# A change to a kernel

A Trainium2 kernel in Tile. Each change is traced through the code before it is run; then its result is given, and at the end why.

## The inputs

From the reference program:

~~~python
D_MODEL = 1024
BATCH = 1
SEQ = 512
DEPTH = 2
MIX_WIDTH = D_MODEL
S5_WIDTH = MIX_WIDTH // 2
S5_GROUP_DIM = 16
S5_GROUPS = S5_WIDTH // S5_GROUP_DIM
S5_STATE = 64
S5_DT_MIN = 1e-3
S5_DT_MAX = 1e-1
HG_WIDTH = MIX_WIDTH - S5_WIDTH
HG_HEADS = 4
HG_HEAD_DIM = HG_WIDTH // HG_HEADS
GLA_HEADS = 4
GLA_KEY_WIDTH = D_MODEL // 2
GLA_VALUE_WIDTH = D_MODEL
GLA_DK = GLA_KEY_WIDTH // GLA_HEADS
GLA_DV = GLA_VALUE_WIDTH // GLA_HEADS
GLA_GATE_RANK = 16
GLA_GATE_NORM = 16.0
CHUNK = 64
FFN_HIDDEN = -(-8 * D_MODEL // (3 * 256)) * 256
N_EVEN = (DEPTH + 1) // 2
N_ODD = DEPTH // 2
EVEN_IN = S5_WIDTH + 4 * HG_WIDTH
ODD_IN = 2 * GLA_KEY_WIDTH + 2 * GLA_VALUE_WIDTH
N_MOD = 6
EPS = 1e-6
kernel_name = "hybrid_s5_hgrn2_gla_adaln_block"
~~~

The reference program's inputs, by name, type and shape:

~~~text
x: float32 [1, 512, 1024]
c: float32 [1, 1024]
ada_w: float32 [2, 1024, 6144]
ada_b: float32 [2, 6144]
norm_mix_g: float32 [2, 1024]
norm_ffn_g: float32 [2, 1024]
ev_w_in: float32 [1, 1024, 2560]
ev_w_out: float32 [1, 1024, 1024]
s5_lam_re: float32 [1, 32, 64]
s5_lam_im: float32 [1, 32, 64]
s5_b_re: float32 [1, 32, 64, 16]
s5_b_im: float32 [1, 32, 64, 16]
s5_c_re: float32 [1, 32, 16, 64]
s5_c_im: float32 [1, 32, 16, 64]
s5_d: float32 [1, 512]
s5_log_step: float32 [1, 32]
s5_w_glu: float32 [1, 512, 512]
s5_b_glu: float32 [1, 512]
hg_lb_logits: float32 [3, 512]
hg_norm_g: float32 [1, 128]
od_w_in: float32 [1, 1024, 3072]
od_w_a1: float32 [1, 1024, 16]
od_w_a2: float32 [1, 16, 512]
od_b_a: float32 [1, 512]
gla_norm_g: float32 [1, 256]
od_w_out: float32 [1, 1024, 1024]
ffn_w1: float32 [2, 1024, 2816]
ffn_w3: float32 [2, 1024, 2816]
ffn_w2: float32 [2, 2816, 1024]
final_norm_g: float32 [1024]
~~~

## The kernel

This version passes the check below. Parts that the changes do not touch are left out, as marked.

~~~python
import math
from contextlib import ExitStack, nullcontext
import concourse.bass as bass
import concourse.tile as tile
from concourse import mybir
from concourse._compat import with_exitstack
F32 = mybir.dt.float32
F32R = mybir.dt.float32r
U32 = mybir.dt.uint32
U8 = mybir.dt.uint8
I32 = mybir.dt.int32
AF = mybir.ActivationFunctionType
ALU = mybir.AluOpType
AX = mybir.AxisListType
P = 128
D = 1024
T = 512
KT = D // P
NB = T // P
HID = 2816
S5W = 512
EPS = 1e-6
SLOTS = {"n": 4, "X": 4, "sc": 2, "r": 8, "s": 16, "t": 13}
TABLES = {
    AF.Silu: "silu_and_others", AF.Sin: "silu_and_others", AF.Sigmoid: "sigmoid_and_others",
    AF.Exp: "natural_log_exp_and_others", AF.Ln: "natural_log_exp_and_others",
    AF.Gelu_apprx_tanh: "gelu_apprx_tanh_and_others", AF.Sqrt: "sqrt_and_others",
}
TH = (slice(0, T // 2), slice(T // 2, T))
LEVELS = (1, 2, 4, 8, 16, 32, 64)
MAGIC = 12582912.0
TWO_PI = 6.2831850051879883
PI2_A = 6.28125
PI2_B = 0.0019350051879882812
PI2_C = 3.0199e-07
@with_exitstack
def trunk(
    ctx: ExitStack,
    tc: tile.TileContext,
    x, c, ada_w, ada_b, norm_mix_g, norm_ffn_g, ev_w_in, ev_w_out,
    s5_lam_re, s5_lam_im, s5_b_re, s5_b_im, s5_c_re, s5_c_im, s5_d, s5_log_step,
    s5_w_glu, s5_b_glu, hg_lb_logits, hg_norm_g, od_w_in, od_w_a1, od_w_a2, od_b_a,
    gla_norm_g, od_w_out, ffn_w1, ffn_w3, ffn_w2, final_norm_g,
    cst, lmask, out,
):
    nc = tc.nc
    x = x[0]
    out = out[0]
    cp = ctx.enter_context(tc.tile_pool(name="cp", bufs=1))
    wp = ctx.enter_context(tc.tile_pool(name="wp", bufs=3))
    xp = ctx.enter_context(tc.tile_pool(name="xp", bufs=1))
    hp = ctx.enter_context(tc.tile_pool(name="hp", bufs=2))
    tp = ctx.enter_context(tc.tile_pool(name="tp", bufs=1))
    ap = ctx.enter_context(tc.tile_pool(name="ap", bufs=2))
    sp = ctx.enter_context(tc.tile_pool(name="sp", bufs=4))
    pm = ctx.enter_context(tc.tile_pool(name="pm", bufs=4, space=bass.MemoryType.PSUM))
    pa = ctx.enter_context(tc.tile_pool(name="pa", bufs=2, space=bass.MemoryType.PSUM))
    def tt(name, tag, shape=(P, T), dtype=F32):
        return tp.tile(list(shape), dtype, tag=tag, name=name, bufs=SLOTS[tag])
    def sm(name, shape, dtype=F32, bufs=4):
        return sp.tile(list(shape), dtype, name=name, tag=name, bufs=bufs)
    def const(name, shape, dtype=F32):
        return cp.tile(list(shape), dtype, name=name, tag=name)
    def mm_ps(name, shape=(P, T)):
        return pm.tile(list(shape), F32, tag="mm", name=name)
    def ps_a(name, shape=(P, T)):
        return pa.tile(list(shape), F32, tag="a", name=name)
    def ps_b(name, shape=(P, T)):
        return pa.tile(list(shape), F32, tag="b", name=name)
    V, A, G, PE = nc.vector, nc.scalar, nc.gpsimd, nc.tensor
    def act(o, i, f, **kw):
        return A.activation(out=o, in_=i, func=f, **kw)
    table = {"set": None, "last": None}
    order = mybir.DependencyInfo(mybir.DependencyClass.NoSync, mybir.DependencyReason.DATA)
    def tact(o, i, f, **kw):
        def queue(new):
            if table["last"] is not None:
                tc.add_manual_dep(new.ins, table["last"].ins.name, order, reason="table sets in order")
            table["last"] = new
        if table["set"] != TABLES[f]:
            table["set"] = TABLES[f]
            queue(A.preload_act_table_set(TABLES[f]))
        ins = act(o, i, f, **kw)
        queue(ins)
        return ins
    def ttv(e, o, a, b, op):
        e.tensor_tensor(out=o, in0=a, in1=b, op=op)
    def tsv(e, o, a, s1, op0, s2=None, op1=None):
        if s2 is None:
            e.tensor_scalar(out=o, in0=a, scalar1=s1, scalar2=None, op0=op0)
        else:
            e.tensor_scalar(out=o, in0=a, scalar1=s1, scalar2=s2, op0=op0, op1=op1)
    def stt(o, a, s, b, op0, op1):
        V.scalar_tensor_tensor(out=o, in0=a, scalar=s, in1=b, op0=op0, op1=op1)
    cs = const("cs", [P, P + 2])
    nc.sync.dma_start(out=cs, in_=cst[:, 0 : P + 2])
    ident = cs[:, 0:P]
    gpar = cs[:, P : P + 2]
    rows2 = tt("rows2", "n", (32, P))
    nc.sync.dma_start(out=rows2[0:8, :], in_=c.rearrange("o (k p) -> (o k) p", p=P))
    xin = hp.tile([P, NB, D], F32, tag="h", name="xin", bufs=2)
    xtok = [xin[:, b, :] for b in range(NB)]
    for b in range(NB):
        nc.sync.dma_start(out=xtok[b], in_=x[b * P : (b + 1) * P, :])
    rows1 = tt("rows1", "n", (P, P))
    nc.sync.dma_start(out=rows1[0:96, :], in_=ada_b.rearrange("l (k p) -> (l k) p", p=P))
    nc.sync.dma_start(out=rows1[96:112, :], in_=norm_mix_g.rearrange("l (k p) -> (l k) p", p=P))
    nc.sync.dma_start(out=rows1[112:128, :], in_=norm_ffn_g.rearrange("l (k p) -> (l k) p", p=P))
    nc.scalar.dma_start(out=rows2[12:16, :], in_=s5_b_glu.rearrange("o (k p) -> (o k) p", p=P))
    nc.scalar.dma_start(out=rows2[16:28, :], in_=hg_lb_logits.rearrange("o (k p) -> (o k) p", p=P))
# ... lines 111 to 140 left out
    V.tensor_copy(out=cols2, in_=tps[:, 0:32])
    tact(cond, cols2[:, 0:8], AF.Silu)
    tps = ps_a("tps")
    PE.transpose(tps[:, 0:P], rows1, ident)
    V.tensor_copy(out=cols1, in_=tps[:, 0:P])
    def ada_loads():
        for l, pieces in later:
            n = 2 * len(pieces)
            r = P // n
            src = ada_w[l].rearrange("(k z r) n -> k r z n", z=2, r=r)
            for k in range(4 * n):
                wr = wp.tile([P, 2, T], F32, tag="ar", name=f"ar{l}{pieces[0]}{k}", bufs=2)
                for g in range(n):
                    c0 = pieces[g // 2] * D + g % 2 * T
                    nc.sync.dma_start(out=wr[g * r : g * r + r], in_=src[k, :, :, c0 : c0 + T])
                for j in range(2):
                    yield wr[:, j, :]
    def ada_run():
        loads = ada_loads()
        nxt = [next(loads) for _ in range(2)]
        for l, pieces in later:
            n = 2 * len(pieces)
            acc = ap.tile([P, T], F32, tag="acc", name=f"acc{l}{pieces[0]}", bufs=1)
            for k in range(8 * n):
                nxt.append(next(loads, None))
                w, c_ = nxt.pop(0), conds[n][:, k : k + 1]
                if k == 0:
                    ins = V.tensor_scalar(out=acc, in0=w, scalar1=c_, scalar2=None, op0=ALU.mult)
                else:
                    ins = V.scalar_tensor_tensor(out=acc, in0=w, scalar=c_, in1=acc, op0=ALU.mult, op1=ALU.add)
                tc.keep_in_program_order(ins)
                if k + 1 < 8 * n:
                    yield
            fp = ps_b(f"fold{l}{pieces[0]}")[:, 0 : 4 * n]
            for m in range(4):
                ins = PE.matmul(fp[:, m::4], lhsT=acc[:, m * P : (m + 1) * P], rhs=ind[n], start=True, stop=True)
                if m == 0:
                    tc.keep_in_program_order(ins)
            for j, i in enumerate(pieces):
                c0 = i * 8
                ttv(V, mod[:, l, c0 : c0 + 8], fp[:, j * 8 : j * 8 + 8], cols1[:, l * 48 + c0 : l * 48 + c0 + 8], ALU.add)
                if i in (1, 4):
                    g0 = 96 + (i // 4) * 16 + l * 8
                    stt(gsc[:, l * 2 + i // 4, :], mod[:, l, c0 : c0 + 8], 1.0, cols1[:, g0 : g0 + 8], ALU.add, ALU.mult)
                done.add((l, i))
            yield
    later = [(0, (2, 4)), (0, (3,)), (0, (5,)), (1, (1, 0)), (1, (2, 4)), (1, (3, 5))]
    done = {(0, 0), (0, 1)}
    ada = ada_run()
    def ada_steps():
        n, upto = pace
        for _ in range(n):
            if len(done) < 2 + upto:
                next(ada, None)
    def ada_need(*ps):
        while not done.issuperset(ps):
            next(ada)
    pace = [0, 0]
    xT = [xp.tile([P, T], F32, name=f"x{m}", tag=f"x{m}") for m in range(KT)]
    def wraw(src, nk, name, cols=P):
        raw = wp.tile([P, nk, cols], F32, tag="raw", name=f"raw_{name}", bufs=3)
        nc.sync.dma_start(out=raw, in_=src.rearrange("(k p) n -> p k n", p=P))
        return raw
    def wsplit(raw, nk, name, cols=P, e=nc.vector):
        hi = wp.tile([P, nk, cols], F32R, tag="whi", name=f"whi_{name}", bufs=3)
        act(hi, raw, AF.Copy)
        lo = wp.tile([P, nk, cols], F32R, tag="wlo", name=f"wlo_{name}", bufs=3)
        ttv(e, lo, raw, hi.bitcast(F32), ALU.subtract)
        return hi, lo
    def wload(src, nk, name, cols=P):
        w = wsplit(wraw(src, nk, name, cols), nk, name, cols)
        ada_steps()
        return w
    def split(e, src, name, th, tl):
        hi = tt(f"hi_{name}", th, dtype=F32R)
        lo = tt(f"lo_{name}", tl, dtype=F32R)
        act(hi, src, AF.Copy)
        ttv(e, lo, src, hi.bitcast(F32), ALU.subtract)
        return hi, lo
    def blocks(w, cols=slice(0, P)):
        return [tuple(z[:, k, cols] for z in w) for k in range(w[0].shape[1])]
    def proj(ps, ws, acts, ts=slice(0, T), ks=None):
        n = len(ws)
        for i, ((hi, lo), (ah, al)) in enumerate(zip(ws, acts, strict=True)):
            if ks and i not in ks:
                continue
            PE.matmul(ps, lhsT=hi, rhs=ah[:, ts], start=(i == 0), stop=False)
            PE.matmul(ps, lhsT=hi, rhs=al[:, ts], start=False, stop=False)
            ins = PE.matmul(ps, lhsT=lo, rhs=ah[:, ts], start=False, stop=(i == n - 1))
        return ins
    def proj_halves(todo, acts):
        for ts in TH:
            for ps, ws in todo:
                proj(ps[:, ts], ws, acts, ts)
    def proj_tok(src, acts, name):
        half = KT // 2
        ws = [wload(src[i * half * P : (i + 1) * half * P, :], half, f"{name}{i}", 2 * P) for i in range(2)]
        res = []
        for b0 in range(0, NB, 2):
            ps = mm_ps(f"{name}{b0}", (P, 2, 2 * P))
            for i in range(2):
                o = ps[:, i, :]
                s = slice((b0 + i) * P, (b0 + i + 1) * P)
                for k in range(KT):
                    ah, al = acts[k]
                    hi, lo = (z[:, k % half, :] for z in ws[k // half])
                    PE.matmul(o, lhsT=ah[:, s], rhs=hi, start=(k == 0), stop=False)
                    PE.matmul(o, lhsT=ah[:, s], rhs=lo, start=False, stop=False)
                    PE.matmul(o, lhsT=al[:, s], rhs=hi, start=False, stop=(k == KT - 1))
            res.append(ps)
        return res
    eps = const("eps", [P, 1])
    G.memset(eps, EPS)
    def inv_rms(name, ss, n, table=True):
        rs, t, v = (sm(f"{name}{i}", ss.shape) for i in ("rs", "nt", "nv"))
        if table:
            tact(rs, ss, AF.Sqrt, scale=1.0 / n, bias=eps)
        tsv(V, v, ss, 1.0 / n, ALU.mult, EPS, ALU.add)
        if table:
            V.reciprocal(out=rs, in_=rs)
        else:
            tsv(V, t.bitcast(I32), v.bitcast(I32), 1, ALU.logical_shift_right)
            tsv(V, rs.bitcast(I32), t.bitcast(I32), -1.0, ALU.mult, float(0x5F3759DF), ALU.add)
        for _ in range(1 if table else 3):
            ttv(V, t, rs, rs, ALU.mult)
            stt(t, t, -0.5, v, ALU.mult, ALU.mult)
            stt(rs, t, 1.5, rs, ALU.add, ALU.mult)
        return rs
    def norm_stats(name, z):
        ts, nb, pst, tag = TH[z], NB // 2, (ps_a, ps_b)[z], "nX"[z]
        sums = tt(f"na_{name}", tag, (P, 2, T // 2))
        for m in range(KT):
            sq = sums[:, m] if m < 2 else tt(f"nsq_{name}{m}", tag, (P, T // 2))
            act(sq, xT[m][:, ts], AF.Square)
            if 1 < m < KT - 1:
                i = int(m not in (2, 4))
                ttv(V if i and not z else G, sums[:, i], sums[:, i], sq, ALU.add)
        parts = [sums[:, 0], sums[:, 1], sq]
        ps = pst(f"nst_{name}", (P, nb + 1, P))
        rb, st = ps[:, 0:nb, :], ps[:, nb, 0:nb]
        for i, q in enumerate(parts):
            for b in range(nb):
                PE.matmul(st, lhsT=q[:, b * P : (b + 1) * P], rhs=eb[:, b, 0:nb],
# ... lines 284 to 290 left out
    def norm_parts(name):
        hh = hp.tile([P, KT, T], F32R, tag="h", name=f"hhi_{name}", bufs=2)
        hl = hp.tile([P, KT, T], F32R, tag="h", name=f"hlo_{name}", bufs=2)
        return [(hh[:, m, :], hl[:, m, :]) for m in range(KT)]
    def norm_out(xn, parts, q, l, base, m):
        hh, hl = parts[m]
        gain, shift = gsc[:, q, m : m + 1], mod[:, l, base + m : base + m + 1]
        act(hh, xn, AF.Identity, scale=gain, bias=shift)
        t = tt(f"ht{l}{m}", "t")
        stt(t, xn, gain, hh.bitcast(F32), ALU.mult, ALU.subtract)
        tsv(V, hl, t, shift, ALU.add)
    def norm_mod(q, l, base, name, parts, z):
        ada_need((l, base // 8), (l, base // 8 + 1))
        rb = norm_stats(f"{name}{z}", z)
        ts = TH[z]
        for m in range(KT):
            hh, hl = (i[:, ts] for i in parts[m])
            shift = mod[:, l, base + m : base + m + 1]
            hf = tt(f"hf_{name}{z}{m}", "nX"[z], (P, T // 2))
            stt(hf, rb, gsc[:, q, m : m + 1], xT[m][:, ts], ALU.mult, ALU.mult)
            act(hh, hf, AF.Identity, bias=shift)
            stt(hl, hf, shift, hh.bitcast(F32), ALU.add, ALU.subtract)
    def ada_first_loads(half):
        tags = iter("s" * 15 + "n")
        ws = []
        for k in range(KT):
            for i in (1, 0):
                w = tt(f"ar0{i}{half}{k}", next(tags))
                nc.sync.dma_start(out=w, in_=ada_w[0, k * P : (k + 1) * P, i * D + half * T : i * D + half * T + T])
                ws.append(w)
        return ws
    def after(ins):
        return tc.issue_after(ins.ins) if ins is not None else nullcontext()
    def ada_first(half, ws, rows=(), n=KT):
# ... lines 325 to 343 left out
        rsb = tt(f"rsb{half}", "sc")[0:1, :]
        act(rsb, row, AF.Copy)
        with after(last):
            for m in range(4):
# ... lines 348 to 360 left out
    def residual(ps, m, l, i, ts=slice(0, T)):
        ada_need((l, i))
        gate = mod[:, l, 8 * i + m : 8 * i + m + 1]
        stt(xT[m][:, ts], ps, gate, xT[m][:, ts], ALU.mult, ALU.add)
# ... lines 365 to 369 left out
    V.tensor_copy(out=msk, in_=mrow)
    def core(os, name, Q, K, F, vw, dv, tag, pst, nw):
# ... lines 372 to 380 left out
        tot, t0 = F, 0
        for li, b in enumerate(LEVELS):
            n = T // (2 * b)
            qv, kv = (z.rearrange("p (n b) -> p n b", b=2 * b) for z in (e0, K))
# ... lines 385 to 399 left out
            if b == 64:
                act(sc[0:64, :, 64:], ps[0:64], AF.Copy)
            else:
                V.copy_predicated(
# ... lines 404 to 413 left out
        kt = tt(f"kT_{name}", "X", (P, 3, P))
        act(kt, ps, AF.Copy)
        st = [None]
        for w in range(3):
# ... lines 418 to 421 left out
            S = S2[:, w * dv % (2 * P) :][:, 0:dv]
# ... lines 423 to 436 left out
    def in_step(*runs):
        runs = list(runs)
        while runs:
            runs = [r for r in runs if next(r, runs) is not runs]
    def head_out(name, os, gate, dv, rtag, pst, table):
        res = [tuple(tt(f"{i}_y_{name}{v}", rtag, dtype=F32R) for i in ("hi", "lo")) for v in range(dv // P)]
        def run():
            for po, ws in os:
# ... lines 445 to 450 left out
                rs = inv_rms("h", ss, dv, table)
                for i, w in enumerate(ws):
                    stt(y[:, i, :], po[:, i, :], rs[:, i : i + 1], gate(w), ALU.mult, ALU.mult)
                for v, (hi, lo) in enumerate(res):
                    ps = pst(f"yT_{name}{v}{ws[0]}", (P, n * P))
                    for i in range(n):
                        PE.transpose(ps[:, i * P : (i + 1) * P], y[:, i, v * P : (v + 1) * P], ident)
                    act(hi[:, ts], ps, AF.Copy)
                    ttv(V, lo[:, ts], ps, hi[:, ts].bitcast(F32), ALU.subtract)
                yield
        return res, run()
    def lower_bounds():
# ... lines 463 to 467 left out
        for i in range(3):
            ttv(V, z[1 + i], lg_[i], z[0], ALU.subtract)
            tact(z[1 + i], z[1 + i], AF.Exp)
        ttv(V, z[4], z[1], z[2], ALU.add)
        ttv(V, z[4], z[4], z[3], ALU.add)
        V.reciprocal(out=z[4], in_=z[4])
# ... lines 474 to 478 left out
    def s5_params():
        A_, B_ = prow[:, 2, :], prow[:, 3, :]
        tact(lsrow, lsrow, AF.Exp)
        db = lsrow.unsqueeze(2).to_broadcast([16, 2, 64])
        for i in range(2):
# ... lines 484 to 490 left out
        V.tensor_copy(out=pc[:, 0:64], in_=ps[:, 0:64])
        V.tensor_copy(out=pc[0:32, 64:80], in_=ps[0:32, 64:80])
        lr, li, a, b = (pc[:, i * 16 : (i + 1) * 16] for i in range(4))
        s = const("s5s", [P, 24, 16])
        n, r, sh, ch, sb, cm, ea, p, em, m, e1r, e1i, t0, t1, den, cr, ci, fr, rho, fh, fl, t2 = (s[:, i, :] for i in range(22))
        tact(ea, a, AF.Exp)
        tact(rho, a, AF.Exp, scale=4.0)
        lbs.append(lower_bounds())
        tsv(V, n, b, 1.0 / (2 * math.pi), ALU.mult, MAGIC, ALU.add)
        tsv(V, n, n, MAGIC, ALU.subtract)
        tsv(V, t0, n, PI2_A, ALU.mult)
        ttv(V, r, b, t0, ALU.subtract)
        tsv(V, t0, n, PI2_B, ALU.mult)
        ttv(V, r, r, t0, ALU.subtract)
        tsv(V, t0, n, PI2_C, ALU.mult)
        ttv(V, r, r, t0, ALU.subtract)
        tsv(V, fr, r, 4.0 / (2 * math.pi), ALU.mult)
        tsv(V, t2, fr, MAGIC, ALU.add, MAGIC, ALU.subtract)
        ttv(V, fr, fr, t2, ALU.subtract)
        fr_r = const("s5fr", [P, 16], F32R)
        V.tensor_copy(out=fr_r, in_=fr)
        V.tensor_copy(out=fh, in_=fr_r.bitcast(F32))
        ttv(V, fl, fr, fh, ALU.subtract)
        tact(sh, r, AF.Sin, scale=0.5)
        act(t1, r, AF.Abs)
        tact(ch, t1, AF.Sin, scale=-0.5, bias=hpic)
        ttv(V, sb, sh, ch, ALU.mult)
        tsv(V, sb, sb, 2.0, ALU.mult)
# ... lines 519 to 527 left out
        V.copy_predicated(out=em, mask=mk, data=p)
# ... lines 529 to 535 left out
        V.reciprocal(out=den, in_=den)
# ... lines 537 to 541 left out
        ttv(V, t1, e1r, li, ALU.mult)
        ttv(V, t0, t0, t1, ALU.subtract)
        ttv(V, ci, t0, den, ALU.mult)
        L = const("s5L", [P, 2, 16, 5])
# ... lines 546 to 548 left out
        V.tensor_copy(out=L[:, 1, :, 1], in_=e1i)
        for k in range(2, 5):
            i, j = k // 2, k - k // 2
            ttv(V, t0, L[:, 0, :, i], L[:, 0, :, j], ALU.mult)
            ttv(V, t1, L[:, 1, :, i], L[:, 1, :, j], ALU.mult)
            ttv(V, L[:, 0, :, k], t0, t1, ALU.subtract)
            ttv(V, t0, L[:, 0, :, i], L[:, 1, :, j], ALU.mult)
            ttv(V, t1, L[:, 1, :, i], L[:, 0, :, j], ALU.mult)
            ttv(V, L[:, 1, :, k], t0, t1, ALU.add)
        return L, cr, ci, rho, fh, fl, pc
    def s5_in_out_loads():
        bn = wp.tile([P, 2, 16, 16], F32, tag="ar", name="bn", bufs=2)
        cn = wp.tile([P, 2, 4, 2, 64], F32, tag="ar", name="cn", bufs=2)
        for i, src in enumerate((s5_b_re, s5_b_im)):
            nc.sync.dma_start(out=bn[:, i], in_=src[0].rearrange("(j g) p h -> (g p) j h", g=2))
        for i, src in enumerate((s5_c_re, s5_c_im)):
            for g in range(2):
                nc.sync.dma_start(out=cn[:, i, :, g, :], in_=src[0].rearrange("(q g) h p -> (g h) q p", g=8))
        return [bn[:, i] for i in range(2)], cn
    def s5_in_out(prm, bn, cn):
# ... lines 569 to 571 left out
        for i in range(2):
# ... lines 573 to 575 left out
            ttv(G, v, bn[1 - i], cib, ALU.mult)
            ttv(G, u, u, v, ALU.add if i else ALU.subtract)
            bb.append(u)
        Cc = const("s5c", [P, 2, 16, 16])
        for i in range(2):
# ... lines 581 to 584 left out
            ps = ps.rearrange("p q j g h -> p (q j) g h")
            for g, hs in enumerate(halves):
                act(Cc[hs, i], ps[hs, :, g, :], AF.Copy, scale=1.0 - 2.0 * i)
        return bb, Cc
    zeros = {}
    def zeroed(name):
        if name not in zeros:
            zeros[name] = tt(f"{name}z", "s", (P, 4, 4, 32))
            G.memset(zeros[name], 0.0)
        return zeros[name]
    def s5_mats(q):
        L, pc = prm[0], prm[6]
        bb, Cc = bc
        js = slice(q * 4, q * 4 + 4)
        def cmul(xr, xi, k0, neg, name):
            sh = [P, 4, 4, 16]
            xr, xi = (z.unsqueeze(2).to_broadcast(sh) for z in (xr, xi))
            lr, li = (L[:, z, js, k0 : k0 + 4].unsqueeze(3).to_broadcast(sh) for z in (0, 1))
            t = [tt(f"{name}{q}{z}", "s", (P, 2, 4, 4, 16)) for z in "ab"]
            ttv(G, t[0][:, 0], xr, lr, ALU.mult)
            ttv(G, t[0][:, 1], xi, li, ALU.mult)
            ttv(G, t[0][:, 0], t[0][:, 0], t[0][:, 1], ALU.add if neg else ALU.subtract)
            ttv(G, t[1][:, 0], xi, lr, ALU.mult)
            ttv(G, t[1][:, 1], xr, li, ALU.mult)
            ttv(G, t[1][:, 0], t[1][:, 0], t[1][:, 1], ALU.subtract if neg else ALU.add)
            dst = [zeroed(f"{name}d{i}") for i in range(2)]
            for i in range(2):
                for g, hs in enumerate(halves):
                    act(dst[i][hs, :, :, g * 16 : g * 16 + 16], t[i][hs, 0], AF.Copy)
            return [z.rearrange("p j k c -> p j (k c)") for z in dst]
        B = cmul(bb[0][:, js, :], bb[1][:, js, :], 0, False, "B")
        W = cmul(Cc[:, 0, js, :], Cc[:, 1, js, :], 1, True, "W")
        mp = ps_b(f"M{q}", (P, 4, 16))
        for j in range(4):
            for i in range(2):
                PE.matmul(mp[:, j, :], lhsT=B[i][:, j, :], rhs=Cc[:, i, q * 4 + j, :], start=(i == 0), stop=(i == 1))
        mv = sm("s5M", [P, 4, 2, 16], bufs=1)
        ttv(V, mv, mp.unsqueeze(2).to_broadcast([P, 4, 2, 16]),
            gpar.unsqueeze(1).unsqueeze(3).to_broadcast([P, 4, 2, 16]), ALU.mult)
        mv = mv.rearrange("p j g h -> p j (g h)")
        Km = zeroed("K")
        dk = sm("dk", [32, 4, 32], bufs=1)
        ttv(V, dk, ident[0:32, 0:32].unsqueeze(1).to_broadcast([32, 4, 32]),
            pc[0:32, 64 + q * 4 : 68 + q * 4].unsqueeze(2).to_broadcast([32, 4, 32]), ALU.mult)
        ttv(V, dk, mv[0:32], dk, ALU.add)
        for k in range(4):
            for s in range(4 - k):
                r = 3 - s
                act(Km[32 * r : 32 * r + 32, :, s + k, :], dk if k == 0 else mv[32 * k : 32 * k + 32], AF.Copy)
        Wn = []
        for i in range(2):
            ps = ps_b(f"wnp{q}{i}", (P, 4, P))
            for j in range(4):
                PE.transpose(ps[:, j, :], B[i][:, j, :], ident)
            w = tt(f"wn{q}{i}", "s", (P, 4, P))
            act(w, ps, AF.Copy)
            Wn.append(w)
        return Km, Wn, W
    def s5_tables(q):
        fh, fl = prm[4:6]
        js = slice(q * 4, q * 4 + 4)
        shp = [P, 4, P]
        cb = cidx.unsqueeze(1).to_broadcast(shp)
        ph = tt(f"ph{q}", "r", shp)
        cosT = tt(f"cos{q}", "r", shp)
        ttv(G, ph, fh[:, js].unsqueeze(2).to_broadcast(shp), cb, ALU.mult)
        tsv(V, cosT, ph, MAGIC, ALU.add, MAGIC, ALU.subtract)
        ttv(G, ph, ph, cosT, ALU.subtract)
        ttv(G, cosT, fl[:, js].unsqueeze(2).to_broadcast(shp), cb, ALU.mult)
        ttv(G, ph, ph, cosT, ALU.add)
        tsv(V, ph, ph, 0.5, ALU.min, -0.5, ALU.max)
        act(cosT, ph, AF.Abs)
        tact(cosT, cosT, AF.Sin, scale=-TWO_PI, bias=hpic)
        tact(ph, ph, AF.Sin, scale=TWO_PI)
        return cosT, ph
    def s5_block(q, uT, mats, rot):
        rho = prm[3]
        Km, Wn, (Wr, Wi) = mats
        cosT, sinT = rot
        shp = [P, 4, P]
        U = tt(f"U{q}", "X" if q < 3 else "s", (P, 4, P))
        for j in range(4):
            for s in range(4):
                r = 3 - s
                V.tensor_copy(out=U[32 * r : 32 * r + 32, j, :], in_=uT[32 * j : 32 * j + 32, s:T:4])
        vps = []
        for i in range(2):
            ps = ps_b(f"vps{q}{i}", (P, 4, P))
            for j in range(4):
                PE.matmul(ps[:, j, :], lhsT=Wn[i][:, j, :], rhs=U[:, j, :], start=True, stop=True)
            vps.append(ps)
        t = [tt(f"rz{q}{z}", "s", shp) for z in "abcd"]
        ttv(V, t[0], vps[0], cosT, ALU.mult)
        ttv(V, t[1], vps[1], sinT, ALU.mult)
        ttv(V, t[2], vps[1], cosT, ALU.mult)
        ttv(V, t[3], vps[0], sinT, ALU.mult)
        ttv(V, t[0], t[0], t[1], ALU.add)
        ttv(G, t[2], t[2], t[3], ALU.subtract)
        z = [t[1], t[3]]
        for i in range(2):
            for j in range(4):
                V.tensor_tensor_scan(
                    out=z[i][:, j, :], data0=rho[:, q * 4 + j : q * 4 + j + 1].to_broadcast([P, P]),
                    data1=t[2 * i][:, j, :], initial=0.0, op0=ALU.mult, op1=ALU.add)
        ttv(V, t[0], z[0], cosT, ALU.mult)
        ttv(G, t[2], z[1], sinT, ALU.mult)
        ttv(V, t[0], t[0], t[2], ALU.subtract)
        ttv(V, z[0], z[0], sinT, ALU.mult)
        ttv(G, z[1], z[1], cosT, ALU.mult)
        ttv(V, z[0], z[0], z[1], ALU.add)
        yp = ps_b(f"yp{q}", (P, 4, P))
        for j in range(4):
            PE.matmul(yp[:, j, :], lhsT=Km[:, j].rearrange("p t c -> p (t c)"), rhs=U[:, j, :], start=True, stop=False)
            PE.matmul(yp[:, j, 1:], lhsT=Wr[:, j, :], rhs=t[0][:, j, 0 : P - 1], start=False, stop=False)
            PE.matmul(yp[:, j, 1:], lhsT=Wi[:, j, :], rhs=z[0][:, j, 0 : P - 1], start=False, stop=True)
        yf = tt(f"yf{q}", "r")
        for j in range(4):
            for s in range(4):
                act(yf[32 * j : 32 * j + 32, s:T:4], yp[32 * s : 32 * s + 32, j, :], AF.Copy)
        return yf
    def s5_glu(yf):
        wg = []
        for i in range(2):
            w = wsplit(wraw(s5_w_glu[0, i * 2 * P : (i + 1) * 2 * P, :], 2, f"wg{i}", T), 2, f"wg{i}", T, V)
            wg += [tuple(z[:, k, :] for z in w) for k in range(2)]
        yr = [split(V, y, f"yr{k}", "s", "s") for k, y in enumerate(yf)]
        res = []
        for m in range(4):
            ps = mm_ps(f"glu{m}")
            proj(ps, [tuple(z[:, m * P : (m + 1) * P] for z in w) for w in wg], yr)
            y = tt(f"ys{m}", "s")
            tact(y, ps, AF.Sigmoid, bias=cols2[:, 12 + m : 13 + m])
            ttv(G, y, y, yf[m], ALU.mult)
            res.append(split(V, y, f"ys{m}", "s", "s"))
        return res
    def ffn(l, h, then):
        w1, w3, w2 = ffn_w1[l], ffn_w3[l], ffn_w2[l]
        nh = HID // P
        t0 = 0
        for part, n in enumerate((12, 10)):
            gs = []
            for t in range(t0, t0 + n):
                pace[:] = 2 * int(part > 0 or t > 1), 10
                cs_ = slice(t * P, (t + 1) * P)
                ups = []
                for i, w in ((1, w1), (3, w3)):
                    w = wload(w[:, cs_], KT, f"f{i}_{l}{t}")
                    ups.append(((mm_ps if t else (ps_a, ps_b)[i // 3])(f"f{i}_{l}{t}"), blocks(w)))
                    if t:
                        proj(*ups[-1], h)
                if not t:
                    proj_halves(ups, h)
                (pa_, _), (pb_, _) = ups
                g = tt(f"g{l}{t}", "n")
                tact(g, pa_, AF.Silu)
                ttv(V, g, g, pb_, ALU.mult)
                gs.append(split(V, g, f"g{l}{t}", "s", "t"))
            rows = slice(t0 * P, (t0 + n) * P)
            nm = KT - 2 * part
            for m in range(nm):
                ws = []
                for i in range(2):
                    r0 = (t0 + i * n // 2) * P
                    ws += blocks(wload(w2[r0 : r0 + n // 2 * P, m * P : (m + 1) * P], n // 2, f"c{l}{part}{m}{i}"))
                ps = mm_ps(f"f2_{l}{part}{m}")
                proj(ps, ws, gs)
                residual(ps, m, l, 5)
                if part:
                    then(m, None)
            t0 += n
        ws = []
        for k in range(0, n, 2):
            r0 = (t0 - n + k) * P
            raw = wp.tile([P, 2, 2 * P], F32, tag="raw", name=f"raw_d{l}{k}", bufs=3)
            nc.sync.dma_start(out=raw, in_=w2[r0 : r0 + 2 * P, nm * P :].rearrange("(k p) n -> p k n", p=P))
            w = split(V, raw.rearrange("p k n -> p (k n)"), f"d{l}{k}", *("rr" if k < 8 else "tt"))
            ws += [tuple(q[:, j * 2 * P : (j + 1) * 2 * P] for q in w) for j in range(2)]
        for z, ts in enumerate(TH):
            for m in range(nm, KT):
                ps = mm_ps(f"f2_{l}{m}{z}", (P, T // 2))
                c = slice((m - nm) * P, (m - nm + 1) * P)
                proj(ps, [tuple(q[:, c] for q in w) for w in ws], gs, ts)
                residual(ps, m, l, 5, ts)
                then(m, z)
    def out_first(w, ys, l):
        n = len(ys)
        for m in range(KT):
            ws = wload(w[0 : n * P, m * P : (m + 1) * P], n, f"o{l}{m}")
            ps = mm_ps(f"op{l}{m}")
            proj(ps, blocks(ws), ys)
            residual(ps, m, l, 2)
    def out_rest(w, ys, l, then):
        n = len(ys)
        ws = []
        for k in range(n):
            raw = wp.tile([P, D], F32, tag="raw", name=f"raw_or{l}{k}", bufs=3)
            nc.sync.dma_start(out=raw, in_=w[D - (n - k) * P : D - (n - k - 1) * P, :])
            ws.append([split(V, raw[:, i * T : (i + 1) * T], f"or{l}{k}{i}", "s", "s") for i in range(D // T)])
        for z, ts in enumerate(TH):
            for m in range(0, KT, 2):
                ps = mm_ps(f"or{l}{m}{z}", (P, 2, T // 2))
# ... lines 786 to 791 left out
    def then_norm(q, l, base, name, res):
        res += norm_parts(name)
        def then(m, z):
            if m == KT - 1 and z is not None:
                norm_mod(q, l, base, name, res, z)
        return then
# ... lines 798 to 803 left out
    raw = [wraw(us[q], KT, f"u{q}") for q in range(2)]
# ... lines 805 to 813 left out
    xn = hp.tile([P, NB, D], F32, tag="h", name="xn", bufs=2)
# ... lines 815 to 818 left out
    for m in range(KT):
        ps = mm_ps(f"xps{m}")
        for b in range(NB):
            PE.transpose(ps[:, b * P : (b + 1) * P], xtok[b][:, m * P : (m + 1) * P], ident)
        act(xT[m], ps, AF.Copy)
    for b in range(NB):
        if b % 2:
            act(xn[:, b, :], xtok[b], AF.Copy, scale=xrs[:, b : b + 1])
        else:
            tsv(V, xn[:, b, :], xtok[b], xrs[:, b : b + 1], ALU.mult)
    h = norm_parts("m0")
    xns = []
    for m in range(KT):
# ... lines 832 to 836 left out
        else:
            xns.append(tt(f"xnT{m}", "t"))
            act(xns[-1], ps, AF.Copy)
    ups = [mm_ps(f"u{q}") for q in range(4)]
    wu = [blocks(wsplit(raw[0], KT, "u0", e=G))]
# ... lines 842 to 844 left out
    def u_part(q, ks):
        def run(ins):
            with after(ins):
                return proj(ups[q], wu[q], h, ks=ks)
        return run
# ... lines 850 to 858 left out
    for i in range(2):
        w = split(V, raw[3][:, 4 * i : 4 * i + 4, :].rearrange("p k n -> p (k n)"), f"u3{i}", "t", "t")
        wu[3] += blocks([z.rearrange("p (k n) -> p k n", n=P) for z in w])
    u_part(3, range(4))(fold1)
    tps = ps_b("tps")
    for n in (2, 4):
        PE.transpose(tps[:, 8 * n : 16 * n], crow[n].rearrange("k g p -> k (g p)"), ident[0 : 8 * n, 0 : 8 * n])
        tact(conds[n], tps[:, 8 * n : 16 * n], AF.Silu)
    bc = s5_in_out(prm, *bcl)
    for q in range(4):
        proj(ups[q], wu[q], h, ks=second)
    rot = [s5_tables(q) for q in range(4)]
    ng = const("ng", [P, 2 * P])
    hng = ng[:, 0:P]
    nc.scalar.dma_start(out=hng, in_=hg_norm_g.partition_broadcast(P).rearrange("p o n -> p (o n)"))
    def tok_tiles(src, name, f, tag):
        os = [tt(f"{name}{i}s", tag, (P, 2, 2 * P)) for i in range(2)]
        f(os, proj_tok(src, h, name))
        return os
    def keep(os, pss):
        for o, ps in zip(os, pss):
            act(o, ps, AF.Copy)
    def hg_gate(os, pss):
        for o, ps in zip(os, pss):
            tact(o, ps, AF.Sigmoid)
            ttv(V, o, o, ps, ALU.mult)
            o4 = o.rearrange("p w (g n) -> p (w g) n", g=2)
            ttv(G, o4, o4, hng.unsqueeze(1).to_broadcast([P, 4, P]), ALU.mult)
    def hg_fq(hd):
        c0 = S5W + hd * P
        hi, lo = wload(win[:, c0 : c0 + P], KT, f"hq{hd}")
        psq = mm_ps(f"hq{hd}")
        proj(psq, blocks((hi, lo)), h)
        c0 = S5W + 512 + hd * P
        hi, lo = wload(win[:, c0 : c0 + P], KT, f"hf{hd}")
        ps = (ps_a if hd < 2 else mm_ps)(f"hf{hd}")
        proj(ps, blocks((hi, lo)), h)
        Q = tt(f"hq{hd}", "t")
        K = tt(f"hk{hd}", "t")
        lg = tt(f"lg{hd}", "t")
        tact(Q, psq, AF.Sigmoid)
        tact(lg, ps, AF.Sigmoid)
        tact(K, ps, AF.Sigmoid, scale=-1.0)
        ttv(V, Q, Q, psq, ALU.mult)
        tsv(V, K, K, oml[:, hd : hd + 1], ALU.mult)
        tsv(V, lg, lg, oml[:, hd : hd + 1], ALU.mult, lb[:, hd : hd + 1], ALU.add)
        return Q, K, lg
    def hg_v(pr):
        c0 = S5W + 2 * 512 + pr * 2 * P
        return tok_tiles(win[:, c0 : c0 + 2 * P], f"hv{pr}", keep, "t")
    def hg_g(pr):
        c0 = S5W + 3 * 512 + pr * 2 * P
        return tok_tiles(win[:, c0 : c0 + 2 * P], f"hg{pr}", hg_gate, "n")
    def hg_core(hd, os, fq, vt, pst):
        cs_ = slice((hd % 2) * P, (hd % 2 + 1) * P)
        return core(os, f"h{hd}", *fq, lambda w: vt[w // 2][:, w % 2, cs_], P, "t", pst, 4 if hd < 2 else 2)
    def hg_out(hd, os, gt, pst):
        cs_ = slice((hd % 2) * P, (hd % 2 + 1) * P)
        return head_out(f"h{hd}", os, lambda w: gt[w // 2][:, w % 2, cs_], P, "r", pst, hd > 1)
    def hg_outs(*runs):
        in_step(*(r for _, r in runs))
        return sum((res for res, _ in runs), [])
    yfs = []
    heads = []
    mats = [s5_mats(0)]
    def s5_next():
        q = len(yfs)
        yfs.append(s5_block(q, ups[q], mats[q], rot[q]))
        if q < 3:
            mats.append(s5_mats(q + 1))
    def gelu():
        for y in yfs:
            tact(y, y, AF.Gelu_apprx_tanh)
    os = [[] for _ in range(4)]
    pace[:] = 3, 3
    s5_next()
    fq0 = hg_fq(0)
    s5_next()
    v0 = hg_v(0)
    fq1 = hg_fq(1)
    s5_next()
    g0 = hg_g(0)
    in_step(hg_core(0, os[0], fq0, v0, ps_a), hg_core(1, os[1], fq1, v0, ps_a))
    s5_next()
    v1 = hg_v(1)
    fq2 = hg_fq(2)
    heads += hg_outs(hg_out(0, os[0], g0, ps_a), hg_out(1, os[1], g0, ps_a))
    gelu()
    fq3 = hg_fq(3)
    pace[0] = 8
    g1 = hg_g(1)
    ys = s5_glu(yfs)
    in_step(hg_core(2, os[2], fq2, v1, ps_a), hg_core(3, os[3], fq3, v1, ps_b))
    heads += hg_outs(hg_out(2, os[2], g1, ps_a), hg_out(3, os[3], g1, ps_b))
    out_first(ev_w_out[0], ys + heads[:2], 0)
    a1 = tt("a1", "X", (P, KT, 16))
    nc.sync.dma_start(out=a1, in_=od_w_a1[0].rearrange("(k p) n -> p k n", p=P))
    a1r = const("a1r", [P, KT, 32], F32R)
    act(a1r[:, :, 0:16], a1, AF.Copy)
    ttv(V, a1r[:, :, 16:32], a1, a1r[:, :, 0:16].bitcast(F32), ALU.subtract)
    a2 = tt("a2", "n", (96, 512))
    for i in range(6):
        nc.sync.dma_start(out=a2[16 * i : 16 * i + 16, :], in_=od_w_a2[0])
    a2r = tt("a2r", "X", (96, 512), F32R)
    act(a2r, a2, AF.Copy)
    ttv(V, a2r[64:96, :], a2[64:96, :], a2r[64:96, :].bitcast(F32), ALU.subtract)
    h = []
    out_rest(ev_w_out[0], heads[2:], 0, then_norm(1, 0, 24, "f0", h))
    h1 = []
    ffn(0, h, then_norm(2, 1, 0, "m1", h1))
    h = h1
    win = od_w_in[0]
    def gla_qk(hd, i):
        c0 = 512 * i + hd * P
        w = wload(win[:, c0 : c0 + P], KT, f"g{'qk'[i]}{hd}")
        return (mm_ps if hd or i else ps_b)(f"g{'qk'[i]}{hd}"), blocks(w)
    qk = [gla_qk(0, i) for i in range(2)]
    ps = ps_a("ga1")
    for ts in TH:
        for k in range(KT):
            for i, z in enumerate(h[k]):
                PE.matmul(ps[0:32, ts], lhsT=a1r[:, k, :], rhs=z[:, ts], start=(k + i == 0), stop=(k + i == KT))
        for p, ws in qk:
            proj(p[:, ts], ws, h, ts)
    ga = tt("ga", "X", dtype=F32R)
    for i in (0, 64):
        act(ga[i : i + 32, :], ps[0:32, :], AF.Copy)
    ttv(V, ga[32:64, :], ps[0:32, :], ga[0:32, :].bitcast(F32), ALU.subtract)
    gng = ng
    nc.scalar.dma_start(out=gng, in_=gla_norm_g.partition_broadcast(P).rearrange("p o n -> p (o n)"))
    def gla_gate(os, pss):
        for o, ps in zip(os, pss):
            tact(o, ps, AF.Silu)
            ttv(G, o, o, gng.unsqueeze(1).to_broadcast([P, 2, 2 * P]), ALU.mult)
    heads = []
    for hd in range(4):
# ... lines 995 to 1001 left out
        tsv(V, zt, ps, bcol, ALU.add, 0.0, ALU.min)
        tact(lg, lg, AF.Exp, scale=-1.0)
        tact(lg, lg, AF.Ln, bias=1.0)
        ttv(V, lg, zt, lg, ALU.subtract)
        tact(lg, lg, AF.Exp, scale=1.0 / 16.0)
        Q, K = (tt(f"g{i}{hd}", tag) for i in "qk")
        for i, z in enumerate((Q, K)):
            ps, w = qk[i] if hd == 0 else gla_qk(hd, i)
            if hd:
                proj(ps, w, h)
            act(z, ps, AF.Copy, scale=(P ** -0.5, 1.0)[i])
        c0 = 1024 + hd * 256
        vt = tok_tiles(win[:, c0 : c0 + 2 * P], f"gv{hd}", keep, tag)
        c0 = 2048 + hd * 256
        gt = tok_tiles(win[:, c0 : c0 + 2 * P], f"gr{hd}", gla_gate, tag)
        os = []
        in_step(core(os, f"g{hd}", Q, K, lg, lambda w, vt=vt: vt[w // 2][:, w % 2, :], 2 * P, tag, pst, 2))
        if hd == 3:
            out_first(od_w_out[0], heads, 1)
        heads += hg_outs(head_out(f"g{hd}", os, lambda w, gt=gt: gt[w // 2][:, w % 2, :], 2 * P, "r" if hd < 2 else tag, pst, hd == 3))
    h = []
    out_rest(od_w_out[0], heads[6:], 1, then_norm(3, 1, 24, "f1", h))
# ... lines 1024 to 1028 left out
    def finish(m, z):
        if "x" not in fin:
            fin["x"] = hp.tile([P, NB, D], F32, tag="h", name="xfin", bufs=2)
        bs = range(NB) if z is None else range(z * NB // 2, (z + 1) * NB // 2)
        n, s = len(bs), slice(bs[0], bs[-1] + 1)
        ps = ps_a(f"fin{m}{z}", (P, n, P))
        for i, b in enumerate(bs):
            PE.transpose(ps[:, i, :], xT[m][:, b * P : (b + 1) * P], ident)
        sq = tt(f"fsq{m}{z}", "n", (P, n, P))
        g = fg[m // 4][:, m % 4 * P : m % 4 * P + P]
        if m < KT - 1 or z is None:
# ... lines 1040 to 1042 left out
            return
        for i, b in enumerate(bs):
            act(sq[:, i, :], ps[:, i, :], AF.Square, accum_out=fss[:, m, b : b + 1])
        ss = sm("fs", [P, n])
        V.tensor_reduce(out=ss, in_=fss[:, :, s].rearrange("p m b -> p b m"), op=ALU.add, axis=AX.X)
        rs = inv_rms("f", ss, D)
        for i, b in enumerate(bs):
            ob = wp.tile([P, D], F32, tag=("raw", "ar")[z], name=f"ob{b}", bufs=3 - z)
            q = (nc.sync, nc.scalar)[i % 2 * z]
            for c in (slice(0, D // 2), slice(D // 2, m * P)):
                xb = fin["x"][:, b, c]
                if c.start or not z and i:
                    act(ob[:, c], xb, AF.Copy, scale=rs[:, i : i + 1])
                else:
                    tsv(V, ob[:, c], xb, rs[:, i : i + 1], ALU.mult)
# ... lines 1058 to 1063 left out
_INS = ['x', 'c', 'ada_w', 'ada_b', 'norm_mix_g', 'norm_ffn_g', 'ev_w_in', 'ev_w_out',
# ... lines 1065 to 1067 left out
def _constants():
    import numpy as np
    p = np.arange(P)
    cst = np.zeros((P, 2 * P + 2), np.float32)
    cst[:, 0:P] = np.eye(P)
    cst[:, P] = (p // 16) % 2 == 0
    cst[:, P + 1] = (p // 16) % 2 == 1
    cst[:, P + 2 :] = p[None, :]
    cols = np.arange(64)
    lm = [((p[:, None] // (2 * b) == cols[None, :] // b) & (p[:, None] % (2 * b) < b)) for b in LEVELS]
    return cst, np.concatenate(lm, axis=1).astype(np.float32)
def kernel(**inputs):
# ... lines 1080 to 1087 left out
    for name, a in named:
        arrays[f"in_{name}_dram"] = a
        args.append(nc.dram_tensor(f"in_{name}_dram", a.shape, mybir.dt.from_np(a.dtype), kind="ExternalInput").ap())
    args.append(nc.dram_tensor("out_dram", (1, T, D), F32, kind="ExternalOutput").ap())
    with tile.TileContext(nc, schedule_with_timeline_sim=True) as tc:
        trunk(tc, *args)
    r = run_bass_kernel_spmd(nc, [arrays], core_ids=[0])
    return r.results[0]["out_dram"]
~~~

## The check

Each version is built for the chip and then run in the instruction-level simulator with its race detector on. The run must end, and the outputs must be finite and agree with the reference within bounds. A version can fail by a data race, a semaphore race, a deadlock, NaN or inf, wrong values, a read of memory that it has not written, or a refusal by the build. The simulator fills memory that was never written with NaN and refuses most reads of bytes that still belong to an earlier tile. Tile gives a tile its slot at its first write; tiles of one tag take their slots in the order in which the code first writes them, while other ready work may be reordered; a deadlock over slots is found when the kernel is built.

## Change 1, to the kernel above

~~~diff
--- before.py
+++ after.py
@@ -48,6 +48,7 @@
     out = out[0]
     cp = ctx.enter_context(tc.tile_pool(name="cp", bufs=1))
     wp = ctx.enter_context(tc.tile_pool(name="wp", bufs=3))
+    dp = ctx.enter_context(tc.tile_pool(name="dp", bufs=1, space=bass.MemoryType.DRAM))
     xp = ctx.enter_context(tc.tile_pool(name="xp", bufs=1))
     hp = ctx.enter_context(tc.tile_pool(name="hp", bufs=2))
     tp = ctx.enter_context(tc.tile_pool(name="tp", bufs=1))
@@ -211,11 +212,11 @@
         w = wsplit(wraw(src, nk, name, cols), nk, name, cols)
         ada_steps()
         return w
-    def split(e, src, name, th, tl):
+    def split(e, src, name, th, tl, view=lambda z: z):
         hi = tt(f"hi_{name}", th, dtype=F32R)
         lo = tt(f"lo_{name}", tl, dtype=F32R)
-        act(hi, src, AF.Copy)
-        ttv(e, lo, src, hi.bitcast(F32), ALU.subtract)
+        act(view(hi), src, AF.Copy)
+        ttv(e, view(lo), src, view(hi.bitcast(F32)), ALU.subtract)
         return hi, lo
     def blocks(w, cols=slice(0, P)):
         return [tuple(z[:, k, cols] for z in w) for k in range(w[0].shape[1])]
@@ -657,16 +658,21 @@
         tact(cosT, cosT, AF.Sin, scale=-TWO_PI, bias=hpic)
         tact(ph, ph, AF.Sin, scale=TWO_PI)
         return cosT, ph
+    def quarters(name, dst, src):
+        dr = dp.tile([4, P, P], F32, name=f"q_{name}", tag=f"q_{name}")
+        nc.scalar.dma_start(out=dr.rearrange("b p n -> p b n"), in_=src)
+        for b in range(4):
+            nc.gpsimd.dma_start(out=dst[32 * b : 32 * b + 32], in_=dr[b].rearrange("(a c) n -> c a n", c=32))
     def s5_block(q, uT, mats, rot):
         rho = prm[3]
         Km, Wn, (Wr, Wi) = mats
         cosT, sinT = rot
         shp = [P, 4, P]
+        ud = tt(f"ud{q}", "s", (P, 4, P))
+        for s in range(4):
+            act(ud[:, 3 - s, :], uT[:, s:T:4], AF.Copy)
         U = tt(f"U{q}", "X" if q < 3 else "s", (P, 4, P))
-        for j in range(4):
-            for s in range(4):
-                r = 3 - s
-                V.tensor_copy(out=U[32 * r : 32 * r + 32, j, :], in_=uT[32 * j : 32 * j + 32, s:T:4])
+        quarters(f"U{q}", U, ud)
         vps = []
         for i in range(2):
             ps = ps_b(f"vps{q}{i}", (P, 4, P))
@@ -697,24 +703,24 @@
             PE.matmul(yp[:, j, :], lhsT=Km[:, j].rearrange("p t c -> p (t c)"), rhs=U[:, j, :], start=True, stop=False)
             PE.matmul(yp[:, j, 1:], lhsT=Wr[:, j, :], rhs=t[0][:, j, 0 : P - 1], start=False, stop=False)
             PE.matmul(yp[:, j, 1:], lhsT=Wi[:, j, :], rhs=z[0][:, j, 0 : P - 1], start=False, stop=True)
-        yf = tt(f"yf{q}", "r")
-        for j in range(4):
-            for s in range(4):
-                act(yf[32 * j : 32 * j + 32, s:T:4], yp[32 * s : 32 * s + 32, j, :], AF.Copy)
-        return yf
+        yo = tt(f"yo{q}", "s", (P, 4, P))
+        act(yo, yp, AF.Copy)
+        yd = tt(f"yd{q}", "r", (P, 4, P))
+        quarters(f"y{q}", yd, yo)
+        return yd.rearrange("p s n -> p n s")
     def s5_glu(yf):
         wg = []
         for i in range(2):
             w = wsplit(wraw(s5_w_glu[0, i * 2 * P : (i + 1) * 2 * P, :], 2, f"wg{i}", T), 2, f"wg{i}", T, V)
             wg += [tuple(z[:, k, :] for z in w) for k in range(2)]
-        yr = [split(V, y, f"yr{k}", "s", "s") for k, y in enumerate(yf)]
+        yr = [split(V, y, f"yr{k}", "s", "s", lambda z: z.rearrange("p (n s) -> p n s", s=4)) for k, y in enumerate(yf)]
         res = []
         for m in range(4):
             ps = mm_ps(f"glu{m}")
             proj(ps, [tuple(z[:, m * P : (m + 1) * P] for z in w) for w in wg], yr)
             y = tt(f"ys{m}", "s")
             tact(y, ps, AF.Sigmoid, bias=cols2[:, 12 + m : 13 + m])
-            ttv(G, y, y, yf[m], ALU.mult)
+            ttv(G, y.rearrange("p (n s) -> p n s", s=4), y.rearrange("p (n s) -> p n s", s=4), yf[m], ALU.mult)
             res.append(split(V, y, f"ys{m}", "s", "s"))
         return res
     def ffn(l, h, then):
~~~

### Trace

1. Hunks in order.
 - New pool `dp`, in DRAM, bufs=1.
 - `split` gains `view`, applied to `hi`, `lo` and the bitcast of `hi`; the default is the identity.
 - New `quarters`: one DRAM tile [4,128,128] per name, one DMA out on the scalar queue, four DMAs back on gpsimd.
 - In `s5_block`, sixteen V copies into `U` become four ACT copies into `ud{q}` (tag "s") plus `quarters`.
 - The output's sixteen ACT copies become one copy into `yo{q}` (tag "s"), `quarters` into `yd{q}` (tag "r", same 2 KiB per partition as `yf`), and a permuted view as return value.
 - `s5_glu` passes a view to `split`, and its G multiply works on three [128,128,4] views.

2. Does the input path place the same numbers?
 - Before: `U[32 * r + c, j, n] = uT[32 * j + c, 4n + s]`, with r = 3 - s.
 - Now `act(ud[:, 3 - s, :], uT[:, s:T:4], AF.Copy)` gives ud[p, r, n] = uT[p, 4n+3-r]. The DRAM write through `"b p n -> p b n"` gives dr[b,p,n] = ud[p,b,n]. The read `"(a c) n -> c a n", c=32` puts dr[b, 32a+c, n] at dst[32b+c, a, n].
 - First, b=0: U[c,a,n] = ud[32a+c,0,n] = uT[32a+c,4n+3]; the old code with s=3, r=0 has the same.
 - Middle, b=2: partition 64+c, s=1, equal. Last, b=3: partition 96+c, s=0, equal.
 - The fold is exact.

3. Output path.
 - Before: yf[32j+c, 4n+s] = yp[32s+c, j, n].
 - Now dr[j,p,n] = yo[p,j,n] and yd[32j+c, a, n] = dr[j, 32a+c, n] = yp[32a+c, j, n], so a is s.
 - The view `"p s n -> p n s"` has y[p,n,s] at logical time 4n+s. For j=3, s=1, n=127: yd[96+c,1,127] = yp[32+c,3,127], time 509, as before.

4. Do all consumers of `yfs` understand the [128,128,4] view?
 - `gelu` does `tact(y, y, ...)` with input and output the same view, so elementwise in place.
 - `split` writes `view(hi)`, where `"p (n s) -> p n s", s=4` sends (n,s) to column 4n+s, so `hi` and `lo` come out in natural time order and `proj` slices them flat as before.
 - The subtraction uses the bitcast under the same view: shapes [128,128,4] three times.
 - The later `split(V, y, f"ys{m}", "s", "s")` takes flat `y` with the default view.
 - The multiply pairs y[4n+s] with yf[n,s], all in SBUF, so GpSimd's lack of PSUM access is not touched.
 - No printed line indexes `yfs` any other way; the omitted parts of `head_out` and `core` are not passed it.

5. Is every byte written before it is read?
 - `ud`: s=0..3 fill slots 3,2,1,0, each 128 columns, so 512 columns on 128 partitions. The DRAM tile gets 4·128·128 elements.
 - `U` and `yd`: four DMAs of 32 partitions × 4 × 128 cover 0–31, 32–63, 64–95, 96–127.
 - `yo`: the first matmul per j, `yp[:, j, :]` with start=True, writes all 128 columns, including column 0, which the later `1:` matmuls skip. The yp tile is one 2 KiB bank, read after its matmuls.
 - Nothing is left as NaN.

6. Is the DRAM bounce ordered? The Trainium skill, in its DMA page, states that two DMAs are not ordered by engine or queue and that a dependent one must wait for the first's completion semaphore. Here `dr` is a pool tile; the write and the four reads are accesses of the same tracked tile, so a wait is generated from the read-after-write edge. The tag `q_{name}` is unique (U0..U3, y0..y3), and each call of `quarters` writes a DRAM tile of its own. PE's reads of `U` depend on all four writes to that tile.

7. Operand legality.
 - DMA sides: SBUF `ud`/`yo` to DRAM, DRAM to SBUF. No PSUM end: the copies by ACT precede them, so DMA never touches PSUM.
 - SBUF patterns step partitions only in dim 0 (32 or 128 rows), with later dims inside the row. Innermost runs are 128 contiguous fp32, 512 bytes.
 - F32 to F32 throughout, so no cast, and gpsimd would have allowed one anyway.
 - The last-dim-strided view is used only by compute engines. ACT reading PSUM at step 4 fp32 is element-aligned.
 - Descriptor counts are about 128 runs per return DMA and 512 for the outgoing one, the latter on the scalar queue and far under its 65,535 per engine.

8. Does tag "s" (16 slots) still suffice, or does the build find a cycle?
 - Held through blocks 0 to 2: `zeroed` Bd0, Bd1, Wd0, Wd1, K, five tiles; Wd0, Wd1 and K also through block 3.
 - Before block 0: Wn, two. The four `cmul` temporaries die before the matmuls.
 - Block 0: ud0 makes 8, rz a–d makes at most 12, yo0 makes at most 13. U0 is in "X".
 - Block 3: 5 + 2 + ud3 + U3 + 4 + yo3 = 14 even if nothing is released. ud3 needs only its DMA to be released.
 - Lines 569–575 of `s5_in_out` are partly left out; if its two kept results sat in "s" the total would be 16, still enough, and ud3 is released before yo3 anyway.
 - First-write order is ud, U, rz, yo, then the next mats: each needs only earlier work.

9. `s5_glu` on "s": yr takes 8, res up to 8, as before. By then the yo tiles are released by their outgoing DMAs and the zero tiles after yp3. No cycle there.

10. Tags "r" and "mm".
 - "r" holds cos and ph for four q, eight of eight. yd0 needs a slot from cos0/ph0, whose last readers are the z updates before yp0, so it is free by then, at the same position as old yf0.
 - "mm": `ups` hold all four; ups[q] is now released after four ACT reads, and `hg_fq(0)` waits for that as it waited for V. No later ACT instruction is needed first.

11. Table ordering: `act` with Copy is outside the `tact` chain. The Trainium skill's ScalarE page says copy appears in every set, so it is valid whichever set is active. The chain runs in code order, and gelu's wait on yd's DMAs points backwards to earlier work; no loop forms.

12. SBUF space: no new SBUF tag, and both new tiles are 2 KiB, the size of the tag. The DRAM pool adds eight tiles of 256 KiB in HBM, small there.

13. Weighing: no fault found. The riskiest new access is the gpsimd read of `dr` right after the scalar-queue write; it is closed by `dr = dp.tile(...)`, which makes it a tracked tile. Remaining doubt is builder handling of DRAM tiles with an integer index and a rearranged view. The forecast is a pass.

Verdict before the run: it passes the check (chance of passing: 84 in 100).

### Result

The version passed the check. It also gave the right result on a Trainium2 chip.

## Why change 1 passed

A near version deadlocked:

~~~text
DeadlockException: Deadlock detected!
Tile yf0_2228 (needed by I-2230, InstActivation from kernel.py::72) is waiting for a slot of tag 'r' of pool 'tp' (bufs=8); all of that tag's slots are held by hi_y_h00_2160, hi_y_h10_2162, lo_y_h00_2161, lo_y_h10_2163, yd0_895, yd1_1117, yd2_1467, yd3_1925.
Tile whi_o01_2882 (needed by I-2883, InstActivation from kernel.py::72) is waiting for a slot of tag 'whi' of pool 'wp' (bufs=3); all of that tag's slots are held by whi_o00_2856, whi_wg0_2465, whi_wg1_2471.
Tile ar052_3597 (needed by I-3598, InstDMACopy from kernel.py::155) is waiting for a slot of tag 'ar' of pool 'wp' (bufs=2); all of that tag's slots are held by ar050_2342, ar051_3561.
[cut]
~~~

From that version to this one (the hunks that bear on the fault; 3 others are left out):

~~~diff
--- before.py
+++ after.py
@@ -212,9 +213,9 @@
         ada_steps()
         return w
-    def split(e, src, name, th, tl):
+    def split(e, src, name, th, tl, view=lambda z: z):
         hi = tt(f"hi_{name}", th, dtype=F32R)
         lo = tt(f"lo_{name}", tl, dtype=F32R)
-        act(hi, src, AF.Copy)
-        ttv(e, lo, src, hi.bitcast(F32), ALU.subtract)
+        act(view(hi), src, AF.Copy)
+        ttv(e, view(lo), src, view(hi.bitcast(F32)), ALU.subtract)
         return hi, lo
     def blocks(w, cols=slice(0, P)):
@@ -701,7 +707,6 @@
         act(yo, yp, AF.Copy)
         yd = tt(f"yd{q}", "r", (P, 4, P))
-        for s in range(4):
-            nc.scalar.dma_start(out=yd[:, s, :].rearrange("(j c) n -> c j n", c=32), in_=yo[32 * s : 32 * s + 32])
-        return yd
+        quarters(f"y{q}", yd, yo)
+        return yd.rearrange("p s n -> p n s")
     def s5_glu(yf):
         wg = []
@@ -709,5 +714,5 @@
             w = wsplit(wraw(s5_w_glu[0, i * 2 * P : (i + 1) * 2 * P, :], 2, f"wg{i}", T), 2, f"wg{i}", T, V)
             wg += [tuple(z[:, k, :] for z in w) for k in range(2)]
-        yr = [split(V, y, f"yr{k}", "s", "s") for k, y in enumerate(yf)]
+        yr = [split(V, y, f"yr{k}", "s", "s", lambda z: z.rearrange("p (n s) -> p n s", s=4)) for k, y in enumerate(yf)]
         res = []
         for m in range(4):
@@ -716,5 +721,5 @@
             y = tt(f"ys{m}", "s")
             tact(y, ps, AF.Sigmoid, bias=cols2[:, 12 + m : 13 + m])
-            ttv(G, y, y, yf[m], ALU.mult)
+            ttv(G, y.rearrange("p (n s) -> p n s", s=4), y.rearrange("p (n s) -> p n s", s=4), yf[m], ALU.mult)
             res.append(split(V, y, f"ys{m}", "s", "s"))
         return res
@@ -929,7 +934,6 @@
             mats.append(s5_mats(q + 1))
     def gelu():
-        for q, yd in enumerate(yfs):
-            yfs[q] = tt(f"yf{q}", "r")
-            tact(yfs[q].rearrange("p (n s) -> p s n", s=4), yd, AF.Gelu_apprx_tanh)
+        for y in yfs:
+            tact(y, y, AF.Gelu_apprx_tanh)
     os = [[] for _ in range(4)]
     pace[:] = 3, 3
~~~

Why it holds: each S5 output needs only one slot of tag "r", which `SLOTS` gives eight. `yd{q}` holds one slot for each q, four in all. When `gelu()` runs, `head_out` for h0 and h1 already has `hi` and `lo` in "r": dv = P, so two tiles a head, four more. That makes eight of eight. Gelu, called there, can therefore take no new tile of tag "r", and `tact(y, y, AF.Gelu_apprx_tanh)` works in place.

It can do so because `return yd.rearrange("p s n -> p n s")` only renames the axes of the same bytes. The return to time order happens later, in `split`'s `view`, in tag "s".

The near version did the reordering in gelu: `yfs[q] = tt(f"yf{q}", "r")`. Its message lists exactly the eight holders: yd0 to yd3 and `hi_y`/`lo_y` of h00 and h10. yd0 is freed only after the gelu that writes yf0, and yf0 waits for a slot. The head tiles are last read by `out_first`, which comes after `s5_glu` and also needs the gelu results. The waits on whi_o01 and ar052 are likely knock-on: `whi_wg0` and `whi_wg1` stay held for a glu projection that never runs. The slot rule comes from the code and the message.

The trace in hindsight. Step 4 came nearest: it saw gelu as "elementwise in place". Step 10 counted "r" only up to yd0 and left out the four head tiles that fill it to eight, so the tightest point was not checked. Step 13 ranked the `dr` read as riskiest; the near run shows the slot count was the thin margin there. The result settles the open doubt about DRAM tiles with an integer index and a rearranged view: it built and passed, and the chip run was right. Step 8 rested partly on the left-out lines of `s5_in_out`, taken as at most two tiles in "s".

To carry over. When a change reorders data through an extra tile of a full tag, count every holder of that tag at the point of use, tiles of other stages included. Check that the new tile's writer is not also what releases an old one.
